# A change to a kernel

A Trainium2 kernel in Tile. Each change is traced through the code before it is run; then its result is given, and at the end why.

## The inputs

From the reference program:

~~~python
D_MODEL = 1024
BATCH = 1
SEQ = 512
DEPTH = 2
DEC_BATCH = 8
DEC_SEQ = 8
PAST_LEN = 512
PAGE_SIZE = 128
N_A = DEPTH // 2
N_B = DEPTH - N_A
N_HEADS = 8
HEAD_DIM = 64
V_DIM = 2 * HEAD_DIM
QK_WIDTH = 2 * N_HEADS * HEAD_DIM
V_WIDTH = N_HEADS * V_DIM
CONV_W = 31
_FF_RAW = -(-8 * D_MODEL // 3)
D_FF = -(-_FF_RAW // 256) * 256
N_BUCKETS = 32
MAX_DISTANCE = 128
Q_BLOCK = 128
EPS = 1e-6
kernel_name = "yoco_conformer_diffattn_decoder_step"
_drawn_inputs = setup_inputs
def setup_inputs(seed: int = 0) -> dict:
    key = jax.random.key(seed)
    ks = iter(jax.random.split(key, 48))
    def nrm(shape, scale):
        return jax.random.normal(next(ks), shape, jnp.float32) * scale
    def gain(shape):
        return 1.0 + nrm(shape, 0.02)
    n_pages = PAST_LEN // PAGE_SIZE
    n_used = DEC_BATCH * n_pages
    n_pool = n_used + max(1, n_used // 4)
    perm = jax.random.permutation(next(ks), n_pool)
    page_table = perm[:n_used].reshape(DEC_BATCH, n_pages).astype(jnp.int32)
    d_in = D_MODEL ** -0.5
    return {
        'x_prompt': nrm((BATCH, SEQ, D_MODEL), 1.0),
        'x_sample': nrm((DEC_BATCH, DEC_SEQ, D_MODEL), 1.0),
        'state_conv': nrm((N_A, DEC_BATCH, CONV_W - 1, D_MODEL), 0.5),
        'cache_k': nrm((n_pool, PAGE_SIZE, N_HEADS, 2, HEAD_DIM), 1.0),
        'cache_v': nrm((n_pool, PAGE_SIZE, N_HEADS, V_DIM), 1.0),
        'page_table': page_table,
        'rel_bias': nrm((N_BUCKETS, N_HEADS), 0.5),
        'conv_norm': gain((N_A, D_MODEL)),
        'w_pw1': nrm((N_A, D_MODEL, 2 * D_MODEL), d_in),
        'b_pw1': nrm((N_A, 2 * D_MODEL), 0.02),
        'w_dw': nrm((N_A, CONV_W, D_MODEL), CONV_W ** -0.5),
        'b_dw': nrm((N_A, D_MODEL), 0.02),
        'conv_mid_norm': gain((N_A, D_MODEL)),
        'w_pw2': nrm((N_A, D_MODEL, D_MODEL), d_in),
        'b_pw2': nrm((N_A, D_MODEL), 0.02),
        'kv_norm': gain((D_MODEL,)),
        'w_kv': nrm((D_MODEL, QK_WIDTH + V_WIDTH), d_in),
        'k_norm': gain((HEAD_DIM,)),
        'attn_norm': gain((N_B, D_MODEL)),
        'w_q': nrm((N_B, D_MODEL, QK_WIDTH), d_in),
        'q_norm': gain((N_B, HEAD_DIM)),
        'lambda_q1': nrm((N_B, HEAD_DIM), 0.1),
        'lambda_k1': nrm((N_B, HEAD_DIM), 0.1),
        'lambda_q2': nrm((N_B, HEAD_DIM), 0.1),
        'lambda_k2': nrm((N_B, HEAD_DIM), 0.1),
        'sub_norm': gain((N_B, V_DIM)),
        'w_o': nrm((N_B, V_WIDTH, D_MODEL), V_WIDTH ** -0.5),
        'ffn_norm': gain((DEPTH, D_MODEL)),
        'w_gate': nrm((DEPTH, D_MODEL, D_FF), d_in),
        'w_up': nrm((DEPTH, D_MODEL, D_FF), d_in),
        'w_down': nrm((DEPTH, D_FF, D_MODEL), D_FF ** -0.5),
    }
def setup_inputs(seed=0):
    import zlib
    import numpy as np
    out = dict(_drawn_inputs(seed))
    spreads = {}
    factors = {'conv_norm': 2.668,
     'conv_mid_norm': 3.064,
     'kv_norm': 2.841,
     'k_norm': 2.86,
     'attn_norm': 5.511,
     'q_norm': 5.643,
     'lambda_q1': 3.891,
     'lambda_k1': 6.571,
     'sub_norm': 6.339,
     'ffn_norm': 3.099}
    for name, (base, spread) in spreads.items():
        noise = np.random.default_rng([zlib.crc32(name.encode()), seed]).standard_normal(out[name].shape)
        drawn = base * np.exp(spread * noise) if base else spread * noise
        out[name] = __import__('jax').numpy.asarray(drawn.astype(out[name].dtype))
    for name, factor in factors.items():
        out[name] = (out[name] * factor).astype(out[name].dtype)
    return out
~~~

## The kernel

This version passes the check below. Parts that the changes do not touch are left out, as marked.

~~~python
import math
import concourse.bass as bass
import concourse.tile as tile
from concourse import mybir
F32 = mybir.dt.float32
F32R = mybir.dt.float32r
I32 = mybir.dt.int32
AF = mybir.ActivationFunctionType
ALU = mybir.AluOpType
AX = mybir.AxisListType
PSUM = bass.MemoryType.PSUM
DRAM = bass.MemoryType.DRAM
D = 1024
KT = 8
TP = 512
TS = 64
T = TP + TS
HN = T // 2
H = 8
CW = 31
NF = 22
FGROUPS = (8, 7, 7)
EPS = 1e-6
LAM_INIT = 0.8 - 0.6 * math.exp(-0.3 * 1)
# ... lines 25 to 30 stand in the diff
    nc = tc.nc
    from contextlib import ExitStack
    ctx = ExitStack()
    with ctx:
        pool = lambda name, bufs=1, **k: ctx.enter_context(tc.tile_pool(name=name, bufs=bufs, **k))
# ... lines 36 to 41 left out
        drp = pool("dr", 1, space=DRAM)
        def ps():
            return psp.tile([128, 512], F32, name="ps")
        def tt():
            return tmp.tile([128, 640], F32, name="t")
        def sm(n=8):
            t = small.tile([128, 16], F32, name="sm")
# ... lines 49 to 59 stand in the diff
        ones = const.tile([128, 128], F32, name="ones")
        nc.vector.memset(ones, 1.0)
        mhalf = const.tile([128, 8], F32, name="mhalf")
        nc.vector.memset(mhalf, -0.5)
        cvec = const.tile([128, 1], F32, name="cvec")
        nlam = const.tile([128, 1], F32, name="nlam")
        gq8 = const.tile([128, 1], F32, name="gq8")
# ... lines 67 to 69 left out
        def col(i):
            return vec[:, i:i + 1]
        def split_w(src, n, gains=None):
            raw = wp.tile([128, 1024], F32, name="raw", bufs=9)
            nc.sync.dma_start(out=raw[:, :n], in_=src)
            hi = wp.tile([128, 1024], F32R, name="whi", bufs=2)
            lo = wp.tile([128, 1024], F32R, name="wlo", bufs=2)
            if gains is None:
                nc.scalar.copy(out=hi[:, :n], in_=raw[:, :n])
                nc.vector.tensor_tensor(out=lo[:, :n], in0=raw[:, :n], in1=hi[:, :n].bitcast(F32),
                                        op=ALU.subtract)
            else:
                w = n // len(gains)
                for i, g in enumerate(gains):
                    s = slice(i * w, (i + 1) * w)
                    nc.scalar.activation(out=hi[:, s], in_=raw[:, s], func=AF.Copy, scale=g)
                    nc.vector.scalar_tensor_tensor(out=lo[:, s], in0=raw[:, s], scalar=g,
                                                   in1=hi[:, s].bitcast(F32), op0=ALU.mult, op1=ALU.subtract)
            return hi, lo
        def mm_tile(whi, wlo, nk, xhi, xlo, k0=0):
            p = (ps(), ps())
            for k in range(nk):
                wh = whi[:, k * 128:(k + 1) * 128]
                wl = wlo[:, k * 128:(k + 1) * 128]
                for w, x, last in ((wh, xhi, 0), (wh, xlo, 0), (wl, xhi, 1)):
                    for hf in range(2):
                        nc.tensor.matmul(p[hf][:, :HN], lhsT=w, rhs=x[:, k, hf * HN:(hf + 1) * HN],
                                         start=(k == 0 and w is wh and x is xhi),
                                         stop=(k == nk - 1 and last == 1))
            return p
        def new_x(pl, suffix=""):
            return (pl.tile([128, KT, T], F32R, name="xhi" + suffix), pl.tile([128, KT, T], F32R, name="xlo" + suffix))
        def split_x(xhi, xlo, k, src, g=None):
            if g is None:
                nc.scalar.copy(out=xhi[:, k, :], in_=src)
                nc.vector.tensor_tensor(out=xlo[:, k, :], in0=src, in1=xhi[:, k, :].bitcast(F32), op=ALU.subtract)
            else:
                nc.scalar.activation(out=xhi[:, k, :], in_=src, func=AF.Copy, scale=g)
                nc.vector.scalar_tensor_tensor(out=xlo[:, k, :], in0=src, scalar=g,
                                               in1=xhi[:, k, :].bitcast(F32), op0=ALU.mult, op1=ALU.subtract)
        class Stats:
# ... lines 111 to 114 left out
            def add(self, src):
                if self.n == 0:
                    nc.scalar.activation(out=self.acc[:, :T], in_=src, func=AF.Square)
                else:
                    sq = tt()
                    nc.scalar.activation(out=sq[:, :T], in_=src, func=AF.Square)
                    nc.gpsimd.tensor_tensor(out=self.acc[:, :T], in0=self.acc[:, :T], in1=sq[:, :T], op=ALU.add)
                self.n += 1
            def tok(self):
                p = ps()
                for b in range(5):
                    nc.tensor.matmul(p[:, b:b + 1], lhsT=self.acc[:, b * 128:(b + 1) * 128], rhs=ones[:, 0:1],
                                     start=True, stop=True)
                ms = sm()
                nc.vector.tensor_scalar(out=ms[:, :5], in0=p[:, :5], scalar1=1.0 / D, scalar2=EPS,
                                        op0=ALU.mult, op1=ALU.add)
# ... lines 131 to 138 stand in the diff
                    in0=ident.rearrange("p (o c) -> p o c", o=1).broadcast_to([128, 5, 128]),
                    in1=r[:, 0:5].rearrange("p (b o) -> p b o", o=1).broadcast_to([128, 5, 128]), op=ALU.mult)
                R = tt()
                for hf in range(2):
                    p = ps()
                    nc.tensor.matmul(p[:, :HN], lhsT=ones, rhs=dg[:, hf * HN:(hf + 1) * HN], start=True, stop=True)
                    nc.scalar.copy(out=R[:, hf * HN:(hf + 1) * HN], in_=p[:, :HN])
                return R
        def mul_R(out, p, R):
            for hf in range(2):
                s = slice(hf * HN, (hf + 1) * HN)
                nc.vector.tensor_tensor(out=out[:, s], in0=p[hf][:, :HN], in1=R[:, s], op=ALU.mult)
        def add_h(out, p, h):
# ... lines 152 to 188 stand in the diff
            mkp = sload("mk_p", [H, 640])
            rel4 = sload("rel4", [128, H])
            ohs = sload("oh_s", [128, 2, 576])
# ... lines 192 to 194 left out
            vrow = sp.tile([H, 640], F32, name="vrow")
            for s, n in ((0, 512), (512, 128)):
# ... lines 197 to 203 stand in the diff
                    nc.vector.tensor_tensor(
                        out=lt[:, hf, :, c, :],
                        in0=rel4.rearrange("p (h o) -> p h o", o=1).broadcast_to([128, H, 8]),
                        in1=dmk[:, hf, :].rearrange("p (o t) -> p o t", o=1).broadcast_to([128, H, 8]), op=ALU.mult)
            p = ps()
            p2 = ps()
# ... lines 210 to 221 left out
            le = sp.tile([128, 2], F32, name="le")
            nc.vector.tensor_reduce(out=le, in_=ld, axis=AX.X, op=ALU.add)
            nc.scalar.activation(out=le, in_=le, func=AF.Exp)
            nc.vector.tensor_scalar(out=nlam, in0=le[:, 1:2], scalar1=le[:, 0:1], scalar2=-LAM_INIT,
                                    op0=ALU.subtract, op1=ALU.add)
            nc.vector.scalar_tensor_tensor(out=cvec, in0=sel[:, 1:2], scalar=nlam, in1=sel[:, 0:1],
# ... lines 228 to 310 stand in the diff
                    for k in range(KT):
                        (nc.vector if k % 3 < 2 else nc.gpsimd).tensor_tensor(
                            out=c[:, k, :], in0=c[:, k, :], in1=R[:, :T], op=ALU.mult)
                        nc.scalar.activation(out=c[:, k, :], in_=c[:, k, :], func=AF.Silu, scale=col(V_MID + k))
                        split_x(shi, slo, k, c[:, k, :])
                    xhi, xlo = new_x(actp)
                    st = Stats()
# ... lines 318 to 327 left out
            def last0(m, p):
                if m == 0:
                    xh2.extend(new_x(actp))
                    st2.append(Stats())
                hn = tt()
# ... lines 333 to 339 stand in the diff
        with tc.tile_pool(name="kvq", bufs=1) as kp:
            kT = kp.tile([128, H, T], F32, name="kT")
            qT = kp.tile([128, H, TP], F32, name="qT")
            vv = kp.tile([128, 5, 1024], F32, name="vv")
# ... lines 344 to 349 stand in the diff
                    hi, lo = split_w(A["w_kvq"][idx, k2], 1024, [col(gain + 2 * k2), col(gain + 2 * k2 + 1)])
                    for kk in range(2):
                        k = 2 * k2 + kk
                        wh, wl = hi[:, kk * 512:(kk + 1) * 512], lo[:, kk * 512:(kk + 1) * 512]
                        for b in range(5):
                            n = 128 if b < 4 else 64
                            bs = slice(b * 128, b * 128 + n)
# ... lines 357 to 364 stand in the diff
                def evac_v(b, n, p):
                    dst = vv[:n, b, hf * 512:(hf + 1) * 512]
                    if b % 2 == 0:
                        nc.scalar.activation(out=dst, in_=p[:n, :], func=AF.Copy, scale=rt[0][:n, b:b + 1])
                    else:
# ... lines 370 to 378 stand in the diff
                nc.scalar.activation(out=sq[:n, :512], in_=raw[:n, :512], func=AF.Square)
                ss = sm()
                nc.vector.tensor_reduce(out=ss[:n], in_=sq[:n, :512].rearrange("p (g d) -> p g d", g=8),
                                        axis=AX.X, op=ALU.add)
                nc.vector.tensor_scalar(out=ss[:n], in0=ss[:n], scalar1=1.0 / 64, scalar2=EPS,
                                        op0=ALU.mult, op1=ALU.add)
                rk = sm()
                nc.gpsimd.tensor_tensor(out=rk[:n], in0=ss[:n], in1=mhalf[:n, :8], op=ALU.pow)
                nc.vector.tensor_tensor(
# ... lines 388 to 412 stand in the diff
                                rows = slice(64 * cc, 64 * cc + 64)
                                o = (h_ % 2) * 16 + cc * 8
                                nc.scalar.activation(
# ... lines 416 to 422 stand in the diff
                    K = []
                    V = []
                    for j in range(4):
                        r = nc.sync.value_load(pt[0:1, 4 * b + j:4 * b + j + 1], min_val=0, max_val=39)
                        kt = wp.tile([128, 1024], F32, name="raw", bufs=9)
                        nc.sync.dma_start(out=kt, in_=A["ck"][bass.ds(r, 1)].rearrange("o p n -> p (o n)"))
                        vt = wp.tile([128, 1024], F32, name="raw", bufs=9)
# ... lines 430 to 433 left out
                    for pg in range(4):
                        for par in range(2):
                            for j in range(4):
                                h_ = 2 * j + par
# ... lines 438 to 440 left out
                    for par in range(2):
                        for j in range(4):
                            h_ = 2 * j + par
# ... lines 444 to 449 left out
                    nc.vector.tensor_tensor_reduce(out=t[:, 512:576], in0=s2[:, :64], in1=nbias[:, b, :], scale=1.0,
                                                   scalar=m[:, 0:1], op0=ALU.add, op1=ALU.max, accum_out=m[:, 1:2])
                    nc.vector.tensor_scalar(out=m[:, 2:3], in0=m[:, 1:2], scalar1=-1.0, scalar2=None, op0=ALU.mult)
                    nc.scalar.activation(out=t[:, :T], in_=t[:, :T], func=AF.Exp, bias=m[:, 2:3],
                                         accum_out=m[:, 3:4])
                    nc.vector.reciprocal(out=m[:, 4:5], in_=m[:, 3:4])
# ... lines 456 to 461 stand in the diff
                        n = 128 if k < 4 else 64
                        nc.tensor.matmul(pav[:n, k, :], lhsT=t[:, k * 128:k * 128 + n], rhs=cs, start=True, stop=True)
# ... lines 464 to 469 stand in the diff
                        for k in range(5):
                            for j in range(4):
                                h_ = 4 * g + j
                                es = slice(h_ * 128, (h_ + 1) * 128)
                                if k < 4:
                                    l, r = aT[:, k, 8 * h_:8 * h_ + 32], V[k][:, es]
# ... lines 476 to 482 left out
                    nc.vector.tensor_reduce(out=ss[:, :2], in_=sq[:, :256].rearrange("p (g e) -> p g e", g=2),
                                            axis=AX.X, op=ALU.add)
                    nc.vector.tensor_scalar(out=ss[:, 2:4], in0=ss[:, 0:2], scalar1=1.0 / 128, scalar2=EPS,
                                            op0=ALU.mult, op1=ALU.add)
                    nc.gpsimd.tensor_tensor(out=ss[:, 4:6], in0=ss[:, 2:4], in1=mhalf[:, :2], op=ALU.pow)
                    on = tt()
# ... lines 489 to 494 stand in the diff
                                            identity=ident)
                    src = pT[:, :256].rearrange("p (h t) -> p h t", h=8)[:, :, 0:8]
                    dst = slice(TP + b, T, 8)
# ... lines 498 to 541 stand in the diff
                    r0 = sm()
                    nc.vector.reciprocal(out=r0[:, :4], in_=pr[:, :4])
                    sq = tt()
                    nc.scalar.activation(out=sq[:, :512], in_=po, func=AF.Square)
                    ss = sm()
# ... lines 547 to 550 left out
                    nc.vector.tensor_scalar(out=ss[:, 4:8], in0=ss[:, :4], scalar1=1.0 / 128, scalar2=EPS,
                                            op0=ALU.mult, op1=ALU.add)
                    sc = sm()
                    nc.gpsimd.tensor_tensor(out=sc[:, :4], in0=ss[:, 4:8], in1=mhalf[:, :4], op=ALU.pow)
                    nc.vector.tensor_tensor(out=sc[:, 4:8], in0=sc[:, :4], in1=r0[:, :4], op=ALU.mult)
                    on = tt()
# ... lines 557 to 562 stand in the diff
                                            identity=ident)
# ... lines 564 to 573 stand in the diff
            st = Stats()
            for m in range(KT):
                nc.scalar.dma_start(out=h[:, m, :], in_=hspill[m])
                p = mm_tile(*split_w(A["w_o"][m], 1024), KT, xhi, xlo)
                add_h(h[:, m, :], p, h[:, m, :])
                split_x(yhi, ylo, m, h[:, m, :], col(V_FFN1 + m))
                st.add(h[:, m, :])
# ... lines 581 to 587 stand in the diff
    f = np.float32
    nf = np.maximum(n, 1).astype(f)
    large = 16 + (np.log(nf / f(16)) / f(math.log(128 / 16)) * f(16)).astype(np.int32)
    return np.where(n < 16, n, np.minimum(large, 31))
def _constants():
    import numpy as np
    f = np.float32
    C = {}
# ... lines 596 to 602 left out
    cc = (p // 8) % 2
# ... lines 604 to 626 left out
    C["dmask"] = np.ascontiguousarray(np.tile(np.eye(32, dtype=f), (4, 1)))
    return C
def _layout(i):
# ... lines 630 to 645 left out
    wd = i["w_dw"][0]
# ... lines 647 to 649 left out
    L["w1"] = ca(wtiles(i["w_pw1"][0]).reshape(2, KT, 128, D).transpose(1, 0, 2, 3))
    L["w2"] = wtiles(i["w_pw2"][0])
    L["w_gu"] = ca(np.stack([np.stack([wtiles(i["w_gate"][l]), wtiles(i["w_up"][l])], 1) for l in range(2)], 0))
    L["w_dn"] = ca(np.stack([wtiles(i["w_down"][l]) for l in range(2)], 0))
# ... lines 654 to 665 left out
_OUT = {"yT": (KT, 128, T), "csp": (KT, 128, 30), "css": (KT, 128, 240), "kT": (128, H, T), "vp": (TP, D),
        "vs": (TS, D)}
def kernel(**inputs):
# ... lines 669 to 673 left out
    A = {k: nc.dram_tensor("in_" + k, a.shape, mybir.dt.from_np(a.dtype), kind="ExternalInput").ap()
         for k, a in arrays.items()}
    O = {k: nc.dram_tensor("out_" + k, s, F32, kind="ExternalOutput").ap() for k, s in _OUT.items()}
# ... lines 677 to 691 left out
~~~

## The check

Each version is built for the chip and then run in the instruction-level simulator with its race detector on. The run must end, and the outputs must be finite and agree with the reference within bounds. A version can fail by a data race, a semaphore race, a deadlock, NaN or inf, wrong values, a read of memory that it has not written, or a refusal by the build. The simulator fills memory that was never written with NaN and refuses most reads of bytes that still belong to an earlier tile. Tile gives a tile its slot at its first write; tiles of one tag take their slots in the order in which the code first writes them, while other ready work may be reordered; a deadlock over slots is found when the kernel is built.

## Change 1, to the kernel above

~~~diff
--- before.py
+++ after.py
@@ -25,6 +25,7 @@
 UP = 544
 US = 39 * 8
 PE_TILES = (3, 4, 5, 6, 7)
+NTAP = 13
 V_CONV, V_BPW1, V_BDW, V_MID, V_BPW2, V_KV, V_ATT, V_FFN0, V_FFN1, V_K, V_Q, V_SUB, NVEC = (
     0, 8, 24, 32, 40, 48, 56, 64, 72, 80, 81, 82, 83)
 def build(tc, A, O):
@@ -49,11 +50,11 @@
             return t[:, :n]
         def cload(name, shape, dt=F32):
             t = const.tile(shape, dt, name="c_" + name)
-            nc.scalar.dma_start(out=t, in_=A[name])
+            nc.gpsimd.dma_start(out=t, in_=A[name])
             return t
+        vec = cload("vec", [128, NVEC])
         ident = cload("ident", [128, 128])
         rev = cload("rev", [128, 128])
-        vec = cload("vec", [128, NVEC])
         comb = cload("comb", [128, 88])
         sel = cload("sel", [128, 2])
         pt = cload("pt", [1, 32], I32)
@@ -131,8 +132,9 @@
                 r = const.tile([128, 8], F32, name="rtok", bufs=2)
                 nc.gpsimd.tensor_tensor(out=r[:, :5], in0=ms[:, :5], in1=mhalf[:, :5], op=ALU.pow)
                 return r
-            def bcast(self):
-                r = self.tok()
+            def bcast(self, r=None):
+                if r is None:
+                    r = self.tok()
                 dg = tt()
                 nc.vector.tensor_tensor(
                     out=dg.rearrange("p (b c) -> p b c", b=5),
@@ -152,37 +154,12 @@
             for hf in range(2):
                 s = slice(hf * HN, (hf + 1) * HN)
                 nc.vector.tensor_tensor(out=out[:, s], in0=p[hf][:, :HN], in1=h[:, s], op=ALU.add)
-        def ffn(l, xhi, xlo, st, h, last):
-            R = None
-            f0 = 0
-            with tc.tile_pool(name=f"hid{l}", bufs=1) as hp:
-                for gi, gn in enumerate(FGROUPS):
-                    hhi = hp.tile([128, 8, T], F32R, name="hhi")
-                    hlo = hp.tile([128, 8, T], F32R, name="hlo")
-                    for f in range(gn):
-                        pg = mm_tile(*split_w(A["w_gu"][l, f0 + f, 0], 1024), KT, xhi, xlo)
-                        pu = mm_tile(*split_w(A["w_gu"][l, f0 + f, 1], 1024), KT, xhi, xlo)
-                        if R is None:
-                            R = st.bcast()
-                        g = tt()
-                        mul_R(g, pg, R)
-                        nc.scalar.activation(out=g[:, :T], in_=g[:, :T], func=AF.Silu)
-                        u = tt()
-                        mul_R(u, pu, R)
-                        nc.vector.tensor_tensor(out=u[:, :T], in0=u[:, :T], in1=g[:, :T], op=ALU.mult)
-                        split_x(hhi, hlo, f, u[:, :T])
-                    for m in range(KT):
-                        p = mm_tile(*split_w(A["w_dn"][l, m, :, f0 * 128:(f0 + gn) * 128], gn * 128), gn, hhi, hlo)
-                        if gi < len(FGROUPS) - 1:
-                            add_h(h[:, m, :], p, h[:, m, :])
-                        else:
-                            last(m, p)
-                    f0 += gn
         skew = drp.tile([H, 640], F32, name="skew")
-        with tc.tile_pool(name="setup", bufs=1) as sp:
+        def tables():
+          with tc.tile_pool(name="setup", bufs=1, side="right") as sp:
             def sload(name, shape):
                 t = sp.tile(shape, F32, name="s_" + name)
-                nc.gpsimd.dma_start(out=t, in_=A[name])
+                nc.sync.dma_start(out=t, in_=A[name])
                 return t
             rel = sload("rel", [32, H])
             ohp = sload("oh_p", [32, 640])
@@ -197,7 +174,7 @@
                 p = ps()
                 nc.tensor.matmul(p[:H, :n], lhsT=rel, rhs=ohp[:, s:s + n], start=True, stop=True)
                 nc.vector.tensor_tensor(out=vrow[:, s:s + n], in0=p[:H, :n], in1=mkp[:, s:s + n], op=ALU.add)
-            nc.gpsimd.dma_start(out=skew, in_=vrow)
+            nc.sync.dma_start(out=skew, in_=vrow)
             lt = sp.tile([128, 2, H, 2, 8], F32, name="lt")
             for hf in range(2):
                 for c in range(2):
@@ -228,83 +205,139 @@
                                            op0=ALU.mult, op1=ALU.add)
             nc.vector.tensor_scalar(out=gq8, in0=col(V_Q), scalar1=0.125, scalar2=None, op0=ALU.mult)
             nc.vector.tensor_scalar(out=gsub, in0=col(V_SUB), scalar1=1.0 - LAM_INIT, scalar2=None, op0=ALU.mult)
+        def ffn(l, xhi, xlo, st, h, last):
+            R = None
+            f0 = 0
+            with tc.tile_pool(name=f"hid{l}", bufs=1) as hp:
+                for gi, gn in enumerate(FGROUPS):
+                    hhi = hp.tile([128, 8, T], F32R, name="hhi")
+                    hlo = hp.tile([128, 8, T], F32R, name="hlo")
+                    for f in range(gn):
+                        pg = mm_tile(*split_w(A["w_gu"][l, f0 + f, 0], 1024), KT, xhi, xlo)
+                        if R is None:
+                            r = st.tok()
+                        pu = mm_tile(*split_w(A["w_gu"][l, f0 + f, 1], 1024), KT, xhi, xlo)
+                        if R is None:
+                            R = st.bcast(r)
+                            if l == 0:
+                                tables()
+                        g = tt()
+                        mul_R(g, pg, R)
+                        nc.scalar.activation(out=g[:, :T], in_=g[:, :T], func=AF.Silu)
+                        u = tt()
+                        mul_R(u, pu, R)
+                        nc.vector.tensor_tensor(out=u[:, :T], in0=u[:, :T], in1=g[:, :T], op=ALU.mult)
+                        split_x(hhi, hlo, f, u[:, :T])
+                    for m in range(KT):
+                        p = mm_tile(*split_w(A["w_dn"][l, m, :, f0 * 128:(f0 + gn) * 128], gn * 128), gn, hhi, hlo)
+                        if gi < len(FGROUPS) - 1:
+                            add_h(h[:, m, :], p, h[:, m, :])
+                        else:
+                            last(m, p)
+                    f0 += gn
         hspill = drp.tile([KT, 128, T], F32, name="hspill")
         with tc.tile_pool(name="h0", bufs=1) as hp0:
             h = hp0.tile([128, KT, T], F32, name="h")
             xhi, xlo = new_x(actp)
             st = Stats()
+            w0 = split_w(A["w1"][0, 0], 1024)
             for k in range(KT):
-                (nc.sync if k % 2 == 0 else nc.scalar).dma_start(out=h[:, k, :], in_=A["xT"][k])
+                nc.scalar.dma_start(out=h[:, k, :], in_=A["xT"][k])
+            for k in range(KT):
                 split_x(xhi, xlo, k, h[:, k, :], col(V_CONV + k))
-                st.add(h[:, k, :])
             with tc.tile_pool(name="cv", bufs=1) as cvp:
                 c = cvp.tile([128, KT, T], F32, name="c")
                 smid = Stats()
                 with tc.tile_pool(name="u", bufs=2) as up:
                     wd = up.tile([128, KT, CW], F32, name="wd", bufs=1)
-                    nc.gpsimd.dma_start(out=wd, in_=A["wd"])
+                    nc.sync.dma_start(out=wd, in_=A["wd"])
                     wd4 = up.tile([128, KT, 32], F32, name="wd4", bufs=1)
-                    nc.gpsimd.dma_start(out=wd4, in_=A["wd4"])
+                    nc.sync.dma_start(out=wd4, in_=A["wd4"])
                     dmask = up.tile([128, 32], F32, name="dmask", bufs=1)
-                    nc.gpsimd.dma_start(out=dmask, in_=A["dmask"])
+                    nc.sync.dma_start(out=dmask, in_=A["dmask"])
+                    pend = []
+                    def conv_pe(d, sw, u4):
+                        pa, pb = ps(), ps()
+                        for (pp, off, st_, n) in ((pa, 0, 4, TP), (pb, 540, 32, TS)):
+                            for a in range(8):
+                                for j in range(4):
+                                    nc.tensor.matmul(pp[32 * j:32 * j + 32, :n], lhsT=sw[:, a * 4 + j, :],
+                                                     rhs=u4[:, j, off + st_ * a:off + st_ * a + n],
+                                                     start=(a == 0), stop=(a == 7))
+                        nc.scalar.activation(out=c[:, d, :TP], in_=pa, func=AF.Identity, bias=col(V_BDW + d))
+                        nc.scalar.activation(out=c[:, d, TP:], in_=pb[:, :TS], func=AF.Identity,
+                                             bias=col(V_BDW + d))
+                        smid.add(c[:, d, :])
+                    dve = []
+                    def taps(n):
+                        for _ in range(min(n, len(dve))):
+                            dve.pop(0)()
+                    def tap(d, u, w, o, s, n, st_):
+                        def go():
+                            src = u[:, o + w * st_:o + w * st_ + n]
+                            dst = c[:, d, s:s + n]
+                            if w == 0:
+                                nc.vector.tensor_scalar(out=dst, in0=src, scalar1=wd[:, d, 0:1],
+                                                        scalar2=col(V_BDW + d), op0=ALU.mult, op1=ALU.add)
+                            else:
+                                nc.vector.scalar_tensor_tensor(out=dst, in0=src, scalar=wd[:, d, w:w + 1],
+                                                               in1=dst, op0=ALU.mult, op1=ALU.add)
+                            if w == CW - 1 and s > 0:
+                                smid.add(c[:, d, :])
+                        return go
                     R = None
                     for d in range(KT):
                         u = up.tile([128, UP + US], F32, name="u", bufs=4)
                         nc.gpsimd.memset(u[:, 0:30], 0.0)
                         nc.gpsimd.memset(u[:, 542:544], 0.0)
                         nc.gpsimd.memset(u[:, UP + 304:UP + 312], 0.0)
-                        nc.gpsimd.dma_start(out=u[:, UP:UP + 240], in_=A["state"][d])
-                        pv = mm_tile(*split_w(A["w1"][d, 0], 1024), KT, xhi, xlo)
+                        nc.sync.dma_start(out=u[:, UP:UP + 240], in_=A["state"][d])
+                        pv = mm_tile(*(w0 if d == 0 else split_w(A["w1"][d, 0], 1024)), KT, xhi, xlo)
+                        if d == 0:
+                            for k in range(KT):
+                                st.add(h[:, k, :])
+                        taps(NTAP)
                         pg = mm_tile(*split_w(A["w1"][d, 1], 1024), KT, xhi, xlo)
                         if R is None:
                             R = st.bcast()
-                        with tc.high_priority():
-                            g = tt()
-                            mul_R(g, pg, R)
-                            nc.scalar.activation(out=g[:, :T], in_=g[:, :T], func=AF.Sigmoid, bias=col(V_BPW1 + 8 + d))
-                            v = tt()
-                            mul_R(v, pv, R)
-                            for o, s, n in ((30, 0, TP), (UP + 240, TP, TS)):
-                                nc.vector.scalar_tensor_tensor(
-                                    out=u[:, o:o + n], in0=v[:, s:s + n], scalar=col(V_BPW1 + d), in1=g[:, s:s + n],
-                                    op0=ALU.add, op1=ALU.mult)
-                        nc.gpsimd.dma_start(out=O["csp"][d], in_=u[:, 512:542])
-                        nc.gpsimd.dma_start(out=O["css"][d], in_=u[:, UP + 64:UP + 304])
+                        if len(pend) > 1:
+                            conv_pe(*pend.pop(0))
+                        g = tt()
+                        mul_R(g, pg, R)
+                        nc.scalar.activation(out=g[:, :T], in_=g[:, :T], func=AF.Sigmoid, bias=col(V_BPW1 + 8 + d))
+                        v = tt()
+                        mul_R(v, pv, R)
+                        for o, s, n in ((30, 0, TP), (UP + 240, TP, TS)):
+                            nc.vector.scalar_tensor_tensor(
+                                out=u[:, o:o + n], in0=v[:, s:s + n], scalar=col(V_BPW1 + d), in1=g[:, s:s + n],
+                                op0=ALU.add, op1=ALU.mult)
+                        nc.sync.dma_start(out=O["csp"][d], in_=u[:, 512:542])
+                        nc.sync.dma_start(out=O["css"][d], in_=u[:, UP + 64:UP + 304])
                         if d in PE_TILES:
                             u4 = up.tile([128, 4, 540 + 288], F32, name="u4")
-                            for s in range(4):
-                                for j in range(4):
-                                    nc.gpsimd.dma_start(out=u4[32 * s:32 * s + 32, j, 0:540],
-                                                        in_=u[32 * j:32 * j + 32, s:s + 540])
-                                    nc.gpsimd.dma_start(out=u4[32 * s:32 * s + 32, j, 540:828],
-                                                        in_=u[32 * j:32 * j + 32, UP + 8 * s:UP + 8 * s + 288])
+                            us = drp.tile([128, UP + US], F32, name="us", bufs=3)
+                            nc.sync.dma_start(out=us, in_=u)
+                            for j in range(4):
+                                for dst, o, st_, n in ((0, 0, 1, 540), (540, UP, 8, 288)):
+                                    src = us[32 * j:32 * j + 32, o:o + n]
+                                    nc.sync.dma_start(
+                                        out=u4[:, j, dst:dst + n],
+                                        in_=bass.AP(tensor=src.tensor, offset=src.offset,
+                                                    ap=[[st_, 4], [UP + US, 32], [1, n]]))
                             sw = up.tile([128, 32, 32], F32, name="sw")
                             nc.gpsimd.tensor_tensor(
                                 out=sw, in0=dmask.rearrange("p (o c) -> p o c", o=1).broadcast_to([128, 32, 32]),
                                 in1=wd4[:, d, :].rearrange("p (a o) -> p a o", o=1).broadcast_to([128, 32, 32]),
                                 op=ALU.mult)
-                            pa, pb = ps(), ps()
-                            for (pp, off, st_, n) in ((pa, 0, 4, TP), (pb, 540, 32, TS)):
-                                for a in range(8):
-                                    for j in range(4):
-                                        nc.tensor.matmul(pp[32 * j:32 * j + 32, :n], lhsT=sw[:, a * 4 + j, :],
-                                                         rhs=u4[:, j, off + st_ * a:off + st_ * a + n],
-                                                         start=(a == 0), stop=(a == 7))
-                            nc.scalar.activation(out=c[:, d, :TP], in_=pa, func=AF.Identity, bias=col(V_BDW + d))
-                            nc.scalar.activation(out=c[:, d, TP:], in_=pb[:, :TS], func=AF.Identity,
-                                                 bias=col(V_BDW + d))
+                            pend.append((d, sw, u4))
                         else:
                             for w in range(CW):
                                 for o, s, n, st_ in ((0, 0, TP, 1), (UP, TP, TS, 8)):
-                                    src = u[:, o + w * st_:o + w * st_ + n]
-                                    dst = c[:, d, s:s + n]
-                                    if w == 0:
-                                        nc.vector.tensor_scalar(out=dst, in0=src, scalar1=wd[:, d, 0:1],
-                                                                scalar2=col(V_BDW + d), op0=ALU.mult, op1=ALU.add)
-                                    else:
-                                        nc.vector.scalar_tensor_tensor(out=dst, in0=src, scalar=wd[:, d, w:w + 1],
-                                                                       in1=dst, op0=ALU.mult, op1=ALU.add)
-                        smid.add(c[:, d, :])
+                                    dve.append(tap(d, u, w, o, s, n, st_))
+                        taps(NTAP)
+                    while pend:
+                        conv_pe(*pend.pop(0))
+                    taps(1000)
                 R = smid.bcast()
                 with tc.tile_pool(name="s", bufs=1) as sp2:
                     shi, slo = new_x(sp2, "b")
@@ -333,7 +366,7 @@
                 add_h(hn, p, h[:, m, :])
                 split_x(xh2[0], xh2[1], m, hn[:, :T])
                 st2[0].add(hn[:, :T])
-                nc.gpsimd.dma_start(out=hspill[m], in_=hn[:, :T])
+                nc.sync.dma_start(out=hspill[m], in_=hn[:, :T])
             ffn(0, xhi, xlo, st, h, last0)
         xhi, xlo = xh2
         st = st2[0]
@@ -344,6 +377,7 @@
             qz = kp.tile([128, 8, H, 32], F32, name="qz")
             nc.gpsimd.memset(qz, 0.0)
             rt = [None]
+            late = []
             def proj(idx, gain, evac):
                 P5 = [ps() for _ in range(5)]
                 for k2 in range(4):
@@ -357,8 +391,12 @@
                             nc.tensor.matmul(P5[b][:n, :], lhsT=xhi[:, k, bs], rhs=wh, start=(k == 0), stop=False)
                             nc.tensor.matmul(P5[b][:n, :], lhsT=xhi[:, k, bs], rhs=wl, start=False, stop=False)
                             nc.tensor.matmul(P5[b][:n, :], lhsT=xlo[:, k, bs], rhs=wh, start=False, stop=(k == KT - 1))
-                if rt[0] is None:
-                    rt[0] = st.tok()
+                    if rt[0] is None:
+                        rt[0] = st.tok()
+                    if k2 >= 1:
+                        for _ in range(2):
+                            if late:
+                                late.pop(0)()
                 for b in range(5):
                     evac(b, 128 if b < 4 else 64, P5[b])
             for hf in range(2):
@@ -370,9 +408,9 @@
                         nc.vector.tensor_scalar(out=dst, in0=p[:n, :], scalar1=rt[0][:n, b:b + 1], scalar2=None,
                                                 op0=ALU.mult)
                 proj(2 + hf, V_KV, evac_v)
-            nc.gpsimd.dma_start(out=O["vp"].rearrange("(b p) e -> p b e", p=128), in_=vv[:, 0:4, :])
-            nc.gpsimd.dma_start(out=O["vs"], in_=vv[:64, 4, :])
-            def headnorm(b, n, p, perm):
+            nc.sync.dma_start(out=O["vp"].rearrange("(b p) e -> p b e", p=128), in_=vv[:, 0:4, :])
+            nc.sync.dma_start(out=O["vs"], in_=vv[:64, 4, :])
+            def headnorm(b, n, p, perm, done):
                 raw = tt()
                 nc.scalar.activation(out=raw[:n, :512], in_=p[:n, :], func=AF.Copy, scale=rt[0][:n, b:b + 1])
                 sq = tt()
@@ -388,25 +426,25 @@
                     out=raw[:n, :512].rearrange("p (g d) -> p g d", g=8),
                     in0=raw[:n, :512].rearrange("p (g d) -> p g d", g=8),
                     in1=rk[:n].rearrange("p (g o) -> p g o", o=1).broadcast_to([n, 8, 64]), op=ALU.mult)
-                pT = ps()
-                for i in range(4):
-                    nc.tensor.transpose(out=pT[:, i * 128:i * 128 + n], in_=raw[:n, i * 128:(i + 1) * 128],
-                                        identity=perm[:n, :n])
-                return pT.rearrange("p (i t) -> p i t", i=4)[:, :, :n]
-            for hf in range(2):
-                def evac_k(b, n, p):
-                    pT = headnorm(b, n, p, ident)
-                    nc.scalar.activation(out=kT[:, 4 * hf:4 * hf + 4, b * 128:b * 128 + n], in_=pT, func=AF.Copy,
-                                         scale=col(V_K))
-                proj(hf, V_KV, evac_k)
-            nc.gpsimd.dma_start(out=O["kT"], in_=kT)
-            for hf in range(2):
-                def evac_q(b, n, p):
-                    pT = headnorm(b, n, p, rev if b < 4 else ident)
-                    if b < 4:
-                        nc.scalar.activation(out=qT[:, 4 * hf:4 * hf + 4, b * 128:(b + 1) * 128], in_=pT,
-                                             func=AF.Copy, scale=gq8)
-                    else:
+                def turn():
+                    pT = ps()
+                    for i in range(4):
+                        nc.tensor.transpose(out=pT[:, i * 128:i * 128 + n], in_=raw[:n, i * 128:(i + 1) * 128],
+                                            identity=perm[:n, :n])
+                    done(pT.rearrange("p (i t) -> p i t", i=4)[:, :, :n])
+                late.append(turn)
+            def evac_k(hf):
+                def done(b, n):
+                    return lambda pT: nc.scalar.activation(out=kT[:, 4 * hf:4 * hf + 4, b * 128:b * 128 + n], in_=pT,
+                                                           func=AF.Copy, scale=col(V_K))
+                return lambda b, n, p: headnorm(b, n, p, ident, done(b, n))
+            def evac_q(hf):
+                def done(b):
+                    def go(pT):
+                        if b < 4:
+                            nc.scalar.activation(out=qT[:, 4 * hf:4 * hf + 4, b * 128:(b + 1) * 128], in_=pT,
+                                                 func=AF.Copy, scale=gq8)
+                            return
                         for i in range(4):
                             h_ = 4 * hf + i
                             for cc in range(2):
@@ -416,7 +454,13 @@
                                     out=qz[rows, :, h_, o:o + 8],
                                     in_=pT[rows, i, :].rearrange("p (t b) -> p b t", b=8),
                                     func=AF.Copy, scale=gq8[rows])
-                proj(4 + hf, V_ATT, evac_q)
+                    return go
+                return lambda b, n, p: headnorm(b, n, p, rev if b < 4 else ident, done(b))
+            proj(0, V_KV, evac_k(0))
+            proj(1, V_KV, evac_k(1))
+            proj(4, V_ATT, evac_q(0))
+            nc.sync.dma_start(out=O["kT"], in_=kT)
+            proj(5, V_ATT, evac_q(1))
             xhi, xlo = new_x(actp)
             with tc.tile_pool(name="att", bufs=2) as ap_:
                 def sample(b):
@@ -456,6 +500,8 @@
                     cs = small.tile([128, 88], F32, name="cs", bufs=2)
                     nc.vector.tensor_scalar(out=cs, in0=comb, scalar1=m[:, 4:5], scalar2=cvec,
                                             op0=ALU.mult, op1=ALU.mult)
+                    yield
+                    yield
                     pa = ps()
                     pav = pa[:, :440].rearrange("p (k n) -> p k n", k=5)
                     for k in range(5):
@@ -464,6 +510,7 @@
                     aT = ap_.tile([128, 5, 88], F32, name="aTs")
                     nc.scalar.copy(out=aT[:, 0:4, :], in_=pav[:, 0:4, :])
                     nc.scalar.copy(out=aT[:64, 4, :], in_=pav[:64, 4, :])
+                    yield
                     po = ps()
                     pov = po[:, :256].rearrange("p (g e) -> p g e", g=2)
                     for g in range(2):
@@ -489,6 +536,8 @@
                     nc.vector.tensor_tensor(
                         out=on[:, :256].rearrange("p (g e) -> p g e", g=2), in0=pov,
                         in1=ss[:, 4:6].rearrange("p (g o) -> p g o", o=1).broadcast_to([128, 2, 128]), op=ALU.mult)
+                    yield
+                    yield
                     pT = ps()
                     for g in range(2):
                         nc.tensor.transpose(out=pT[:, g * 128:(g + 1) * 128], in_=on[:, g * 128:(g + 1) * 128],
@@ -498,44 +547,50 @@
                     nc.scalar.activation(out=xhi[:, :, dst], in_=src, func=AF.Copy, scale=gsub)
                     nc.vector.scalar_tensor_tensor(out=xlo[:, :, dst], in0=src, scalar=gsub,
                                                    in1=xhi[:, :, dst].bitcast(F32), op0=ALU.mult, op1=ALU.subtract)
-                def prompt(h_):
+                def head(h_):
                     Tb = ap_.tile([128, 512], F32, name="Tb")
                     base = skew[h_, 0:512]
-                    nc.gpsimd.dma_start(out=Tb, in_=bass.AP(tensor=base.tensor, offset=base.offset,
-                                                            ap=[[1, 128], [1, 512]]))
+                    nc.sync.dma_start(out=Tb, in_=bass.AP(tensor=base.tensor, offset=base.offset,
+                                                          ap=[[1, 128], [1, 512]]))
                     po = ps()
                     s0 = sm()
-                    for i in range(4):
-                        n = 128 * (i + 1)
-                        t = ap_.tile([128, 2, 512], F32, name="pt")
-                        m = sm()
-                        for cc in range(2):
-                            rows = slice(64 * cc, 64 * cc + 64)
-                            S = ps()
-                            nc.tensor.matmul(S[:, :n], lhsT=qT[rows, h_, i * 128:(i + 1) * 128], rhs=kT[rows, h_, :n],
-                                             start=True, stop=True)
-                            nc.vector.tensor_tensor_reduce(out=t[:, cc, :n], in0=S[:, :n], in1=Tb[:, 512 - n:512],
-                                                           scale=-1.0, scalar=3.0e38, op0=ALU.add, op1=ALU.min,
-                                                           accum_out=m[:, cc:cc + 1])
-                            nc.scalar.activation(out=t[:, cc, :n], in_=t[:, cc, :n], func=AF.Exp, scale=-1.0,
-                                                 bias=m[:, cc:cc + 1],
-                                                 accum_out=(s0[:, i:i + 1] if cc == 0 else m[:, 2:3]))
-                        nc.vector.reciprocal(out=m[:, 3:4], in_=m[:, 2:3])
-                        nc.vector.tensor_scalar(out=m[:, 4:5], in0=s0[:, i:i + 1], scalar1=nlam, scalar2=m[:, 3:4],
-                                                op0=ALU.mult, op1=ALU.mult)
-                        a = tt()
-                        nc.vector.scalar_tensor_tensor(out=a[:, :n], in0=t[:, 1, :n], scalar=m[:, 4:5],
-                                                       in1=t[:, 0, :n], op0=ALU.mult, op1=ALU.add)
-                        pT = ps()
-                        for j in range(i + 1):
-                            nc.tensor.transpose(out=pT[:, j * 128:(j + 1) * 128], in_=a[:, j * 128:(j + 1) * 128],
-                                                identity=rev)
-                        aT = ap_.tile([128, 512], F32, name="aT", bufs=3)
-                        nc.scalar.copy(out=aT[:, :n], in_=pT[:, :n])
-                        for j in range(i + 1):
-                            nc.tensor.matmul(po[:, i * 128:(i + 1) * 128], lhsT=aT[:, j * 128:(j + 1) * 128],
-                                             rhs=vv[:, j, h_ * 128:(h_ + 1) * 128], start=(j == 0), stop=(j == i))
-                    return po, s0
+                    for i in (3, 2, 1, 0):
+                        yield prompt(h_, i, Tb, po, s0)
+                    yield sample(h_)
+                    yield prompt_out(h_, po, s0)
+                def prompt(h_, i, Tb, po, s0):
+                    n = 128 * (i + 1)
+                    t = ap_.tile([128, 2, 512], F32, name="pt", bufs=4)
+                    m = sm()
+                    for cc in range(2):
+                        rows = slice(64 * cc, 64 * cc + 64)
+                        S = ps()
+                        nc.tensor.matmul(S[:, :n], lhsT=qT[rows, h_, i * 128:(i + 1) * 128], rhs=kT[rows, h_, :n],
+                                         start=True, stop=True)
+                        nc.vector.tensor_tensor_reduce(out=t[:, cc, :n], in0=S[:, :n], in1=Tb[:, 512 - n:512],
+                                                       scale=-1.0, scalar=3.0e38, op0=ALU.add, op1=ALU.min,
+                                                       accum_out=m[:, cc:cc + 1])
+                        nc.scalar.activation(out=t[:, cc, :n], in_=t[:, cc, :n], func=AF.Exp, scale=-1.0,
+                                             bias=m[:, cc:cc + 1],
+                                             accum_out=(s0[:, i:i + 1] if cc == 0 else m[:, 2:3]))
+                    nc.vector.reciprocal(out=m[:, 3:4], in_=m[:, 2:3])
+                    nc.vector.tensor_scalar(out=m[:, 4:5], in0=s0[:, i:i + 1], scalar1=nlam, scalar2=m[:, 3:4],
+                                            op0=ALU.mult, op1=ALU.mult)
+                    a = t[:, 0, :]
+                    nc.vector.scalar_tensor_tensor(out=a[:, :n], in0=t[:, 1, :n], scalar=m[:, 4:5],
+                                                   in1=t[:, 0, :n], op0=ALU.mult, op1=ALU.add)
+                    yield
+                    yield
+                    pT = ps()
+                    for j in range(i + 1):
+                        nc.tensor.transpose(out=pT[:, j * 128:(j + 1) * 128], in_=a[:, j * 128:(j + 1) * 128],
+                                            identity=rev)
+                    aT = ap_.tile([128, 512], F32, name="aT", bufs=3)
+                    nc.scalar.copy(out=aT[:, :n], in_=pT[:, :n])
+                    yield
+                    for j in range(i + 1):
+                        nc.tensor.matmul(po[:, i * 128:(i + 1) * 128], lhsT=aT[:, j * 128:(j + 1) * 128],
+                                         rhs=vv[:, j, h_ * 128:(h_ + 1) * 128], start=(j == 0), stop=(j == i))
                 def prompt_out(h_, po, s0):
                     pr = ps()
                     nc.tensor.matmul(pr[:, :4], lhsT=rev, rhs=s0[:, :4], start=True, stop=True)
@@ -557,6 +612,8 @@
                     nc.vector.tensor_tensor(
                         out=on[:, :512].rearrange("p (i e) -> p i e", i=4), in0=po.rearrange("p (i e) -> p i e", i=4),
                         in1=sc[:, 4:8].rearrange("p (i o) -> p i o", o=1).broadcast_to([128, 4, 128]), op=ALU.mult)
+                    yield
+                    yield
                     pT = ps()
                     for i in range(4):
                         nc.tensor.transpose(out=pT[:, i * 128:(i + 1) * 128], in_=on[:, i * 128:(i + 1) * 128],
@@ -564,10 +621,24 @@
                     nc.scalar.activation(out=xhi[:, h_, :TP], in_=pT, func=AF.Copy, scale=gsub)
                     nc.vector.scalar_tensor_tensor(out=xlo[:, h_, :TP], in0=pT, scalar=gsub,
                                                    in1=xhi[:, h_, :TP].bitcast(F32), op0=ALU.mult, op1=ALU.subtract)
-                for i in range(8):
-                    po, s0 = prompt(i)
-                    sample(i)
-                    prompt_out(i, po, s0)
+                units = (u for h_ in range(8) for u in head(h_))
+                live = []
+                step = 0
+                more = True
+                while more or live:
+                    for g in list(live):
+                        if next(g, g) is g:
+                            live.remove(g)
+                    if more and len(live) < 6:
+                        g = next(units, None)
+                        if g is None:
+                            more = False
+                        else:
+                            next(g)
+                            live.append(g)
+                    for _ in range(2):
+                        if late:
+                            late.pop(0)()
         with tc.tile_pool(name="h2", bufs=1) as hp2:
             h = hp2.tile([128, KT, T], F32, name="h2")
             yhi, ylo = new_x(hp2, "c")
@@ -581,7 +652,7 @@
             def last1(m, p):
                 y = tt()
                 add_h(y, p, h[:, m, :])
-                nc.gpsimd.dma_start(out=O["yT"][m], in_=y[:, :T])
+                nc.sync.dma_start(out=O["yT"][m], in_=y[:, :T])
             ffn(1, yhi, ylo, st, h, last1)
 def _buckets(n):
     import numpy as np
~~~

### Trace

Step 1, the hunks in order.
- `NTAP = 13`: a count of queued vector operations.
- `cload` moves to the gpsimd queue, and `vec` is loaded first.
- `bcast(self, r=None)`: may take a precomputed `rtok` tile.
- Setup becomes `tables()`, pool "setup" on `side="right"`, loads on sync, called inside `ffn` for `l == 0`. `ffn` moves below it.
- `h0`: `w0` is split early, `st.add` comes after the first `pv`.
- Conv: `pend` defers PE tiles (tags `u4`, `sw`), `dve` defers taps, `us` is a DRAM bounce with `bufs=3`.
- `proj`: `tok` after `k2 == 0`, `late` transposes popped two at a time.
- `headnorm` splits into evacuation and `turn`; `evac_k`, `evac_q` become factories.
- Attention: `sample`, `prompt`, `prompt_out` become generators, tag `pt` goes to `bufs=4`, and a scheduling loop drives `live`.
- `hspill`, output and `yT` stores move to sync.

Step 2, `tables()`. Do later readers see its results? `nlam`, `cvec` and `gq8` are const tiles allocated outside it, and the call inside `ffn(0)` is traced before any attention code. `skew` is allocated before the function. Lines 67 to 69 and 210 to 221 are left out, so `gsub` and `nbias` cannot be read directly. In PSUM, `pg` and `pu` hold four banks at the call, and the printed code adds at most two at a time. The total of SBUF cannot be formed.

Step 3, `r`. With `R is None`, `r = st.tok()` follows `pg`, and `st.bcast(r)` follows `pu`. Both happen on the same first trip, so `r` is bound when used. This closes.

Step 4, taps. Each of d = 0, 1, 2 appends 62, so 186 in total. After d=0, 49 remain; d=1 goes 36, 98, 85; d=2 goes 72, 134, 121; d=3 ends at 95, d=4 at 69, d=5 at 43, d=6 at 17, d=7 at 0. `u0` is finished in d=2 (65 popped), `u1` in d=5, `u2` in d=7. Can `u` with `bufs=4` starve? At d=4 `u0` is free. At d=5 the reads of `u3` (csp, css, us stores) are already traced, so a slot is free. At d=6 `u4` is free. `smid.add` fires at `w == CW - 1 and s > 0`, after the TP part of w=30. No cycle here.

Step 5, `pend`. It holds [3] after d=3 and [3,4] after d=4; d=5 runs `conv_pe(3)` before the new `u4`, giving [4,5]; d=7 leaves [6,7] for the final loop. Two slots of `u4` and `sw` suffice. Banks: `pv` 2, `pg` 2, `pa` and `pb` 2, six in all.

Step 6, `us`. Does `out=us, in_=u` read unwritten bytes? Columns 0:30 memset, 30:542 product, 542:544 memset, 544:784 state, 784:848 product, 848:856 memset: all 856 are written. The reload `ap=[[st_, 4], [UP + US, 32], [1, n]]` gives partition 32s+r the row 32j+r shifted by s or 8s. The last element for the sample part is 544+24+288 = 856, in range. The destination is [128, n] against a [4, 32, n] source. The counts agree, and no printed line shows whether the builder demands equal shapes; the Trainium skill does not say. The multi-step view is on the DRAM side, so the rule in "DMA: Bandwidth & Descriptors" against non-leading dims stepping whole SBUF partitions does not apply to it.

Step 7, `late`. `proj(0)` queues five `turn`s. `proj(1)` pops two after each of k2 = 1, 2, 3, so all five go before its own evacuation. Five `raw` tiles plus one `sq` are live, six of tag `t`; the buffer count is in lines left out. PSUM is five `P5` banks plus one `pT`. The K store after `proj(4)` follows all K turns, since the five from `proj(1)` are popped within `proj(4)`. The five from `proj(5)` pop in the attention loop, two per step at its end. Step 0 starts `prompt(0, 3)` before any pop: does it read unwritten `qT`? It needs `qT[rows, 0, 384:512]`. Head 0 comes from `evac_q(0)`, popped in `proj(5)`. Heads 4 to 7 come later, by which time the queue is empty. Sample 0 reads `qz`; it starts at step 4, and five turns are gone by step 2. This holds.

Step 8, the attention loop, by hand for head 0. Each step first advances every live generator once, then starts one unit with `next(g)`. A `prompt` has three yields: two before `pT`, one after the copy to `aT`. Its segments are therefore start (scores, exp, `a`), an empty one, transposes, and the matmul into `po[:, i * 128:(i + 1) * 128]`. A prompt started at step s writes `po` at step s+3.

Units from `head(0)`: i=3 starts at step 0, i=2 at 1, i=1 at 2, i=0 at 3, `sample(0)` at 4, `prompt_out(0)` at 5. Does `len(live) < 6` delay any? Live after step 2 is three prompts. Step 3 removes i=3 and adds i=0. Step 4 removes i=2 and adds the sample. At step 5 i=1 finishes, leaving two live. The limit never holds a start back.

Step 9, is `po` complete when `prompt_out` runs? i=3 writes columns 384:512 at step 3, i=2 writes 256:384 at step 4, i=1 writes 128:256 at step 5. i=0 at step 5 executes only its transposes and the copy to `aT`; its matmul into columns 0:128 comes at step 6. In the same step 5, after the advances, `prompt_out` starts. Its first segment has no yield before `nc.scalar.activation(out=sq[:, :512], in_=po, func=AF.Square)`, and it also runs `in0=po.rearrange("p (i e) -> p i e", i=4)` before its first yield. Both read all 512 columns, so columns 0:128 are read before the code has written them.

Could dependency tracking repair it? Tile orders accesses in traced order, so the later matmul becomes a write after read, and the read is placed before it. `s0[:, 0:1]` is written at step 3 and is fine; only `po` is short.

What lies in those columns? `po` takes its bank at the i=3 matmul. The tag is shared by all `ps()` tiles, many of them 512 wide, so 0:128 either still belongs to an earlier tile or was never written. "PSUM — Partial Sum Buffer" states that `first_mm` clears bits and not data, so the i=3 group supplies no values there. The simulator refuses such a read.

Step 10, the rest. Later heads run six units apart, and `live` stays below six, so the gap repeats for each head. `pt` has at most three live of four and `aT` is used one step later. V pages (tag `raw`, nine slots) are consumed three steps after a sample starts, before the next sample. The in-place `a = t[:, 0, :]` uses identical addresses.

Step 11, weighing. The early read of `po` columns 0:128 follows from Python's generator order and occurs on every schedule. The unseen pool sizes and the unequal shapes of the `us` reload are only possible build faults. The forecast is a refused read of PSUM bytes that this tile has not written, first met in `prompt_out` of head 0.

Verdict before the run: it reads memory that it has not written, or goes out of bounds (chance of passing: 4 in 100).

### Result

The version read memory that it had not written, or went out of bounds.

~~~text
RuntimeError: Attempt to read data for psum tensor ps_7786 (id: 254) accessed memory that's potentially conflicting with
  - ps_7790 (line 45, 
~~~

## Trying a fix

Step 9 found it: ps_7786 fits `po`, and ps_7790 likely the first `S`, an earlier owner of that bank; line 45 is merely `ps()`'s shared allocation, and the message is cut there. `prompt_out` must start reading one step later, so a leading `yield` suffices.

~~~diff
--- before.py
+++ after.py
@@ -593,4 +593,5 @@
                                          rhs=vv[:, j, h_ * 128:(h_ + 1) * 128], start=(j == 0), stop=(j == i))
                 def prompt_out(h_, po, s0):
+                    yield
                     pr = ps()
                     nc.tensor.matmul(pr[:, :4], lhsT=rev, rhs=s0[:, :4], start=True, stop=True)
~~~

`prompt_out` now starts empty at step 5. At step 6 `prompt(0, 0)`, earlier in `live`, writes columns 0:128 before `prompt_out` reads `po`; later heads repeat this every six steps. `live` peaks at four. `s0` lasts one step longer but ends before the next head's. The new risk is its `on` overlapping the sample's `sq` and `on`, three `t` tiles against six live in `proj`. A later fault in code not yet reached remains possible. Chance of passing: 85 in 100.

The patched version passed the check.

The run confirms that one step of delay closes the refused read and that no other fault stops the check; the patched version was not run on a chip. The patch cures the fault. It gives up one step of the early start of `prompt_out` and keeps the rest of the change. The fixed delay rests on the three `yield`s of `prompt`. That the sample's `sq` shares the tag `t` rests on left-out lines. The overlap that the try calls a new risk is not new: without the patch the sample traces its `sq` and `on` at step 7, before `prompt_out` reads its own `on` in that same step.

## Why change 1 failed

The check decides: most reads of bytes that still belong to an earlier tile are refused, and this one was. Tile follows the traced order, so a matmul traced after the read cannot supply its values. In the passing kernel `prompt` ran all four blocks to their end before `prompt_out` was called. A chip would be harmed too: the code normalises stale columns, and the PSUM page of the Trainium skill says that `first_mm` clears bits, not data.

The trace in hindsight. Steps 8 and 9 decided it, and their count of steps holds against the code and the runs. Steps 2 and 7 left pool sizes and the contents of const tiles open, and step 6 left the unequal shapes of the `us` reload open. The patched version passed without touching any of these places, so in the simulator they hold; the chip was not run for them.

To carry over. When straight-line code becomes generators advanced in turn, count the step at which each unit writes a shared tile and compare it with the step at which the consumer first reads it, and within one step by the order in which the units are advanced, because starting later does not mean that the producer has finished.
